# A change to a kernel

A Trainium2 kernel in raw Bass. Each change is traced through the code before it is run; then its result is given, and at the end why.

## The inputs

From the reference program:

~~~python
D_MODEL = 1024
BATCH = 1
SEQ = 1024
DEPTH = 1
CHUNK = 64
HEAD_DIM = 64
RWKV_WIDTH = D_MODEL // 2
ATT_WIDTH = D_MODEL - RWKV_WIDTH
MIX_WIDTH = RWKV_WIDTH + ATT_WIDTH
RWKV_HEADS = RWKV_WIDTH // HEAD_DIM
ATT_HEADS = ATT_WIDTH // HEAD_DIM
KV_HEADS = 2
GROUP = ATT_HEADS // KV_HEADS
KV_WIDTH = KV_HEADS * HEAD_DIM
WINDOW = 128
WINDOW_CHUNKS = WINDOW // CHUNK
DECAY_LORA = 32
ICLR_LORA = 32
VALUE_LORA = 32
GATE_LORA = 96
D_FF = 2816
CONV_WIDTH = 3
N_ATT_COLS = ATT_WIDTH + 2 * KV_WIDTH
N_RWKV_COLS0 = 3 * RWKV_WIDTH + DECAY_LORA + ICLR_LORA + GATE_LORA
N_RWKV_COLS = N_RWKV_COLS0 + VALUE_LORA
N_IN0 = N_ATT_COLS + N_RWKV_COLS0
N_IN = N_ATT_COLS + N_RWKV_COLS
RMS_EPS = 1e-6
LNX_EPS = 64e-5
NEG_INF = -1e30
kernel_name = "hybrid_rwkv7_swa_sink_convffn_adaln"
~~~

The reference program's inputs, by name, type and shape:

~~~text
x: float32 [1, 1024, 1024]
c: float32 [1, 1024]
ada_w: float32 [1, 1024, 6144]
ada_b: float32 [1, 6144]
norm_mix_g: float32 [1, 1024]
norm_ffn_g: float32 [1, 1024]
w_in0: float32 [1024, 2464]
w_in: float32 [0, 1024, 2496]
shift_mu0: float32 [1696]
shift_mu: float32 [0, 1728]
rwkv_w0: float32 [1, 512]
rwkv_w_up: float32 [1, 32, 512]
rwkv_a0: float32 [1, 512]
rwkv_a_up: float32 [1, 32, 512]
rwkv_v0: float32 [0, 512]
rwkv_v_up: float32 [0, 32, 512]
rwkv_g_up: float32 [1, 96, 512]
rwkv_k_k: float32 [1, 512]
rwkv_k_a: float32 [1, 512]
rwkv_r_k: float32 [1, 8, 64]
rwkv_lnx_g: float32 [1, 512]
rwkv_lnx_b: float32 [1, 512]
attn_q_gain: float32 [1, 64]
attn_k_gain: float32 [1, 64]
attn_sinks: float32 [1, 8]
w_out: float32 [1, 1024, 1024]
ffn_w_up: float32 [1, 1024, 5632]
ffn_conv_w: float32 [1, 3, 5632]
ffn_conv_b: float32 [1, 5632]
ffn_w_down: float32 [1, 2816, 1024]
~~~

## The kernel

This version passes the check below. Parts that the changes do not touch are left out, as marked.

~~~python
import math
from contextlib import ExitStack
import numpy as np
import concourse.bass as bass
from concourse import mybir
F32 = mybir.dt.float32
F32R = mybir.dt.float32r
ALU = mybir.AluOpType
ACT = mybir.ActivationFunctionType
AX_X = mybir.AxisListType.X
P = 128
D = 1024
S = 1024
KT = D // P
HALF = 512
# ... lines 16 to 18 left out
NJ = RW // P
FF = 2816
NF = FF // P
NIN = 20
NADA = 48
# ... lines 24 to 32 left out
V_MU, V_ADAB, V_GMIX, V_GFFN = 0, 20, 68, 76
V_GAIN, V_EPS, V_LEPS, V_SINK = 84, 89, 90, 91
V_TINY, V_CONV = 95, 96
V_N = V_CONV + NF * 2 * 4
J_W0, J_A0, J_KK, J_KA, J_RK, J_G, J_B, J_N = 0, 1, 2, 3, 4, 5, 6, 8
C_ID, C_BLK, C_ONE, C_M4, C_OFF1, C_OFF1T, C_LEV, C_RST = 0, 1, 2, 3, 7, 8, 9, 14
C_N = C_RST + 4
# ... lines 40 to 46 stand in the diff
    t = np.arange(P)
    same = (t[:, None] // CH) == (t[None, :] // CH)
    lower = same & (t[:, None] > t[None, :])
    mats = [np.eye(P), same, np.ones((P, P)),
            lower.T, same & (t[:, None] <= t[None, :]), lower, lower]
    offs = []
    for m in (1, 2, 4, 8, 16, 32):
        pair = (t[:, None] // (2 * m)) == (t[None, :] // (2 * m))
        offs.append(pair & ((t[:, None] // m) % 2 == 1) & ((t[None, :] // m) % 2 == 0))
# ... lines 56 to 62 stand in the diff
            if name not in sems:
                sems[name] = ctx.enter_context(nc.semaphore(name))
            return sems[name]
        def wait(eng, name, n):
            eng.wait_ge(sem(name), n + AHEAD.get(name.rstrip("0123456789"), 0))
        def at(name, kb, shape, dt=F32):
            return nc.alloc_sbuf_tensor_at(name, shape, dt, offset=int(kb * 1024))
        projD = nc.dram_tensor("projD", (NIN - NATT, P, S), F32, kind="Internal").ap()
        mixD = nc.dram_tensor("mixD", (KT, P, S), F32, kind="Internal").ap()
        x1D = nc.dram_tensor("x1D", (KT, P, S), F32, kind="Internal").ap()
        A0 = -(-nc.sbuf_base // 32) * 32 / 1024.0
        ctx.enter_context(nc.sbuf_tensor("arena", [P, 206 * 256], F32))
        vec = at("vec", A0 + 0, [P, V_N])
        jv = at("jv", A0 + 2.5, [P, NJ * J_N])
        omu = at("omu", A0 + 1.5, [P, NIN])
# ... lines 78 to 83 stand in the diff
        wlo = at("wlo", A0 + 29, [P, 2, 1024], F32R)
        B = A0 + 37
        HI = at("HI", B, [P, KT, S], F32R)
        LO = at("LO", B + 32, [P, KT, S], F32R)
        X = at("X", B + 64, [P, KT, S])
        adat = at("adat", B + 96, [P, 4, 1024])
        cond = at("cond", B + 112, [P, 1024])
# ... lines 91 to 96 stand in the diff
        actb = at("actb", B + 64, [P, NF, S])
        gu = at("gu", B + 152, [P, 2, S])
        actH = [at(f"actH{k}", A0 + 13 + 4 * k, [P, S], F32R) for k in range(NF)]
        actL = [at(f"actL{k}", B + 64 + 4 * k, [P, S], F32R) for k in range(NF)]
        DW = NF // 2 * P
        draw = [at("draw0", A0 + 3, [P, DW]), at("draw1", B + 157.5, [P, DW])]
        dlo = [at("dlo0", A0 + 3, [P, DW], F32R), at("dlo1", B + 157.5, [P, DW], F32R)]
        dhi = [at("dhi0", B + 163, [P, DW], F32R), at("dhi1", B + 152, [P, DW], F32R)]
# ... lines 105 to 147 left out
        vn = alloc("vn", [P, 2, P])
# ... lines 149 to 151 left out
        ps = ctx.enter_context(nc.psum_tensor("ps", [P, 8, HALF], F32))
        def cm(n, k=1):
            return con[:, n * P:(n + k) * P]
        ident, blk, ones = cm(C_ID), cm(C_BLK), cm(C_ONE)
        def two(b):
            return ps[:, b:b + 2, :].rearrange("p a b -> p (a b)")
        T_OUT, T_UP = NIN, NIN + KT
        block = ctx.enter_context(nc.Block())
        @block.sync
        def _(sp):
            for name, n in AHEAD.items():
# ... lines 163 to 189 stand in the diff
                        load_w(wout, p, p, i * 2 + 1 + p)
# ... lines 191 to 196 stand in the diff
            with sp.Fori(4, 9) as i:
                in_proj(i, store=True)
            in_proj(9, store=True, last=True)
            for p in range(2):
                wait(sp, f"proj_out{p}", 16 * (NIN - NATT) // 2)
# ... lines 202 to 204 left out
            wait(sp, "tile_mm", NIN)
            sp.dma_start(lwa[:, :], projD[0]).then_inc(sem("lora_in"), 16)
            sp.dma_start(lg[:, :], projD[1]).then_inc(sem("lora_in"), 16)
            sp.dma_start(jv[:, :], jvecs).then_inc(sem("jv_in"), 16)
            def load_pair(j):
                sp.dma_start(rkv[:, :, :], projD[bass.ds(j * 3 + 2, 3)].rearrange("a p s -> p a s")).then_inc(sem("rkv_in"), 16)
                sp.dma_start(lw[:, :, :], loraw[j]).then_inc(sem("rkv_in"), 16)
            def store_y(j, hf):
                wait(sp, "y_ready", j * 2 + hf + 1)
                sp.dma_start(mixD[j, :, hf * HALF:(hf + 1) * HALF], half["yo"]).then_inc(sem("y_out"), 16)
# ... lines 215 to 228 left out
            wait(sp, "y_out", 16 * 2 * NJ)
            with sp.Fori(0, KT // 2) as i:
                for p in range(2):
                    wait(sp, "mix_lo_odd" if p else "mix_lo", i)
                    sp.dma_start(mst[:, p, :], mixD[i * 2 + p]).then_inc(sem(f"mix_in{p}"), 16)
            def out_proj(i, last):
                for p in range(2):
                    wait(sp, "x1_made", i * 2 + p - 1)
                    sp.dma_start(xin[:, p, :], xT[i * 2 + p]).then_inc(sem(f"xin_in{p}"), 16)
                for p in range(2):
# ... lines 239 to 242 left out
                    wait(sp, "x1_made", i * 2 + p + 1)
                    sp.dma_start(x1D[i * 2 + p], X[:, bass.ds(i * 2 + p, 1), :].rearrange("p a s -> p (a s)") ).then_inc(sem("x1_store"), 16)
# ... lines 245 to 247 left out
            def load_down(d, hf):
                sp.dma_start(draw[hf][:, :], wdown[d, :, hf * DW:(hf + 1) * DW]).then_inc(sem(f"wd_in{hf}"), 16)
            wait(sp, "rstd", 2)
# ... lines 251 to 258 left out
            with sp.Fori(0, KT - 1) as d:
# ... lines 260 to 263 left out
                sp.dma_start(outT[d], x1in[:, :]).then_inc(sem("out_out"), 16)
                wait(sp, "out_out", d * 16 + 16)
                sp.dma_start(x1in[:, :], x1D[d + 1]).then_inc(sem("x1_in"), 16)
            wait(sp, "y2_made", KT)
            sp.dma_start(outT[KT - 1], x1in[:, :]).then_inc(sem("out_out"), 16)
# ... lines 269 to 304 stand in the diff
                for g in range(4):
                    act.activation(pe_[:, e, g, :], sb_s[:, e, g, :], ACT.Exp, bias=sm[:, e, 1, g:g + 1],
                                   scale=HD ** -0.5, accum_out=sm[:, e, 3, g:g + 1]).then_inc(sem("p_exp"), 1)
                act.activation(sm[:, e, 4, :], sm[:, e, 2, :], ACT.Exp).then_inc(sem("sink_exp"), 1)
            def pt_evac(c, e):
                wait(act, "p_mm", c + 1)
                wait(act, "o_mm", c - 1)
                act.activation(pt[:, e, :, :].rearrange("p a b -> p (a b)"), ps[:, 6, :], ACT.Copy).then_inc(sem("pt"), 1)
            def head_std(t):
                for hf in range(2):
                    wait(act, "qn_mm", t * 2 + hf + 1)
                    wait(act, "qn", t * 2 + hf - 1)
                    act.activation(asd[:, hf, :], ps[:, 4 + hf, :], ACT.Ln, bias=vec[:, V_EPS:V_EPS + 1], scale=1.0 / HD).then_inc(sem("qln"), 1)
                    wait(act, "qln", t * 2 + hf + 1)
                    act.activation(asd[:, hf, :], asd[:, hf, :], ACT.Exp, scale=-0.5).then_inc(sem("qsd"), 1)
            def attn_tile(i, p):
                t = i * 2 + p
                wait(act, "tile_mm", t + 1)
                act.activation(aqkv[:, t, CH:], two(2 * p), ACT.Copy).then_inc(sem("evac"), 1)
                split_hi(p, i * 16 + 32, t + 1)
                for hf in range(2):
                    wait(act, "qn_mm", t * 2 + hf - 1)
                    wait(act, "evac", t + 1)
                    act.activation(asq[:, hf, :], aqkv[:, t, CH + hf * HALF:CH + (hf + 1) * HALF], ACT.Square).then_inc(sem("qsq"), 1)
            def rwkv_tile(i, p):
                wait(act, "tile_mm", i * 2 + p + 1)
                wait(act, f"proj_out{p}", (i - 3) * 16)
                act.activation(pr[:, p, :], two(2 * p), ACT.Copy, scale=omu[:, bass.ds(i * 2 + p, 1)]).then_inc(sem("unmixed"), 1)
                split_hi(p, i * 16 + 32, i * 2 + p + 1)
            wait(act, "omu", 1)
            wait(act, "h_lo", KT // 2)
            wait(act, "h_lo_odd", KT // 2)
# ... lines 337 to 380 left out
            def kk_norm(it):
                wait(act, "kss_mm", it + 1)
                act.activation(h["nrm"], ps[:, 7, :], ACT.Ln, bias=vec[:, V_TINY:V_TINY + 1]).then_inc(sem("kln"), 1)
                wait(act, "kln", it + 1)
                act.activation(h["nrm"], h["nrm"], ACT.Exp, scale=-0.5).then_inc(sem("nrm"), 1)
            def u_evac(it, par, c):
# ... lines 387 to 389 left out
                act.activation(us[r, cp, :], ps[r, 4, 0:P], ACT.Copy).then_inc(sem("u"), 1)
            def y_evac(it, cp):
                wait(act, "y_mm", it * NCP + cp + 1)
                act.activation(h["y"][:, cp * P:(cp + 1) * P], ps[:, 6, 0:P], ACT.Copy).then_inc(sem("y"), 1)
            def y_var(it):
                wait(act, "yc", it + 1)
                act.activation(h["ysq"], h["yc"], ACT.Square).then_inc(sem("ysq"), 1)
                wait(act, "yvar_mm", it + 1)
                act.activation(h["ysq"], ps[:, 6, :], ACT.Ln, bias=vec[:, V_LEPS:V_LEPS + 1], scale=1.0 / HD).then_inc(sem("yln"), 1)
                wait(act, "yln", it + 1)
                act.activation(h["ysq"], h["ysq"], ACT.Exp, scale=-0.5).then_inc(sem("sd"), 1)
            def step(j, par, first=False, last=False):
                it = j * 2 + par
                jn = j if par == 0 else j + 1
                for cp in range(NCP):
                    wait(act, "nat_mm", it * NCP + cp + 1)
                    act.activation(nat[par][:, cp, :, :].rearrange("p a b -> p (a b)"), ps[:, cp, :], ACT.Copy).then_inc(sem("nat"), 1)
# ... lines 407 to 421 left out
                for cp in range(NCP):
                    wait(act, "wd_mm", it * NCP + cp + 1)
                    act.activation(wd_[par][:, cp, :, :].rearrange("p a b -> p (a b)"), ps[:, cp, 0:384], ACT.Copy).then_inc(sem("wd"), 1)
# ... lines 425 to 442 left out
            y_var(2 * NJ - 1)
            with act.Fori(0, KT // 2) as i:
# ... lines 445 to 453 stand in the diff
                act.activation(dhi[hf][:, :], draw[hf][:, :], ACT.Copy).then_inc(sem("down_hi"), 1)
            def act_hi(k0, k1):
                for k in range(k0, k1):
                    wait(act, "act_made", k + 1)
                    act.activation(actH[k][:, :], actb[:, k, :], ACT.Copy).then_inc(sem("act_hi"), 1)
            def up(f, more):
                for p in range(2):
                    wait(act, "tile_mm", T_UP + f * 2 + p + 1)
                    wait(act, "act_made", f)
                    c = V_CONV + (f * 2 + p) * 4
                    act.activation(gu[:, p, :], two(2 * p + 4 * up.par), ACT.Identity,
                                   bias=vec[:, bass.ds(c + 3, 1)], scale=vec[:, bass.ds(c + 2, 1)]).then_inc(sem("conv0"), 1)
# ... lines 466 to 469 left out
                wait(act, "convolved", f * 2 + 1)
                act.activation(gu[:, 0, :], gu[:, 0, :], ACT.Silu).then_inc(sem("silu"), 1)
# ... lines 472 to 478 left out
            wait(act, "wlo_made", T_UP + 2 * NF)
# ... lines 480 to 485 left out
            with act.Fori(1, KT) as d:
                for hf in range(2):
                    down_hi(hf, d * 16 + 16)
# ... lines 489 to 525 stand in the diff
                    w = aqkv[:, t, CH + hf * HALF:CH + (hf + 1) * HALF]
                    dve.scalar_tensor_tensor(out=w, in0=w, scalar=vec[:, bass.ds(V_GAIN + t, 1)], in1=asd[:, hf, :],
# ... lines 528 to 534 stand in the diff
                                         scalar=vec[:, bass.ds(V_MU + i * 2 + p, 1)], in1=pr[:, p, 1:S],
                                         op0=ALU.mult, op1=ALU.add).then_inc(sem("evac"), 1)
            def scores(c, e):
# ... lines 538 to 540 left out
            def softmax_in(c, e):
# ... lines 542 to 547 left out
                dve.scalar_tensor_tensor(out=sm[:, e, 0, :], in0=sm[:, e, 0, :], scalar=HD ** -0.5,
                                         in1=vec[:, V_SINK:V_SINK + 4], op0=ALU.mult, op1=ALU.max).then_inc(sem("s_small"), 1)
                wait(dve, "s_small", c * 3 + 2)
                dve.tensor_tensor(sm[:, e, 2, :], vec[:, V_SINK:V_SINK + 4], sm[:, e, 0, :], ALU.subtract).then_inc(sem("s_small"), 1)
                wait(dve, "s_small", c * 3 + 3)
                dve.tensor_scalar(sm[:, e, 1, :], sm[:, e, 0, :], -1.0, None, ALU.mult).then_inc(sem("s_nmax"), 1)
            def attn_round(rnd, c):
# ... lines 555 to 559 left out
                wait(dve, "v_mm", rnd + 1)
                wait(dve, "o_mm", c)
                dve.tensor_copy(vn[:, :, :], ps[:, 7, 0:2 * P].rearrange("p (a b) -> p a b", b=P)).then_inc(sem("vn"), 1)
            def probs(c, e):
                wait(dve, "p_exp", c * 4 + 4)
                wait(dve, "sink_exp", c + 1)
                dve.tensor_tensor(sm[:, e, 3, :], sm[:, e, 3, :], sm[:, e, 4, :], ALU.add).then_inc(sem("den"), 1)
# ... lines 567 to 570 left out
            def o_evac(c):
                wait(dve, "o_mm", c + 1)
                dve.tensor_copy(aqkv[:, 0:4, bass.ds(c * CH + CH, CH)], ps[:, 7, 256:512].rearrange("p (a b) -> p a b", b=CH)).then_inc(sem("o_ev"), 1)
            ada4(0, 0)
            ada4(0, 1)
            wait(dve, "h_lo", KT // 2)
            wait(dve, "h_lo_odd", KT // 2)
# ... lines 578 to 597 left out
            with dve.Fori(5, NIN // 2) as i:
                full_round(i, i * 2 - 8)
            for c in (12, 14):
                attn_round(c // 2, c)
                probs(c, 0)
# ... lines 603 to 609 stand in the diff
                wait(dve, f"proj_out{p}", 16 * (NIN - NATT) // 2)
            wait(dve, "o_out", 64)
            dve.memset(sh[:, :, :], 0.0).then_inc(sem("sh_zero"), 1)
# ... lines 613 to 621 left out
            def rows(j, hf):
# ... lines 623 to 628 left out
            def decay_sum(it):
                wait(dve, "lora_ev", it * 3 + 1)
                dve.tensor_tensor_scan(h["cs"], cm(C_RST, 4), h["sg"], 0.0, ALU.mult, ALU.add).then_inc(sem("cs"), 1)
            def k_scaled(it, j, hf):
# ... lines 633 to 635 left out
                dve.tensor_scalar(omka[:, :], jcol(j, J_KA), -1.0, 1.0, ALU.mult, ALU.add).then_inc(sem("km_parts"), 1)
                wait(dve, "km_parts", it * 3 + 1)
                dve.tensor_scalar(h["km"], h["aa"], jcol(j, J_KA), omka[:, 0:1], ALU.mult, ALU.add).then_inc(sem("km_parts"), 1)
# ... lines 639 to 651 left out
            def keep(it, j, par):
# ... lines 653 to 655 left out
                dve.scalar_tensor_tensor(out=g2[par][:, :], in0=h["bon"], scalar=jcol(j, J_B), in1=h["gg"], op0=ALU.add, op1=ALU.mult).then_inc(sem("kept"), 1)
                dve.tensor_copy(pend[par][:, :], pb[:, :].rearrange("p (c t) -> p c t", t=65)[:, :, 64]).then_inc(sem("kept"), 1)
            def state(it, par, c):
                wait(dve, "s_mm", it * 8 + c + 1)
                for hh in range(2):
                    d = slice(64 * hh, 64 * hh + 64)
                    dve.scalar_tensor_tensor(out=sh[d, c + 1, d], in0=sh[d, c, d], scalar=pend[par][d, c:c + 1],
                                             in1=ps[d, 5, d], op0=ALU.mult, op1=ALU.add).then_inc(sem("s"), 1)
# ... lines 664 to 754 left out
            y_centre(2 * NJ - 1)
            output(2 * NJ - 1)
            output2(2 * NJ - 1, 1)
# ... lines 758 to 772 stand in the diff
                    u = two(2 * p + 4 * par)
                    wait(dve, "conv0", f * 2 + p + 1)
                    dve.scalar_tensor_tensor(out=gu[:, p, 1:S], in0=u[:, 0:S - 1], scalar=vec[:, bass.ds(c + 1, 1)],
                                             in1=gu[:, p, 1:S], op0=ALU.mult, op1=ALU.add).then_inc(sem("conv1"), 1)
                    wait(dve, "conv1", f * 2 + p + 1)
                    dve.scalar_tensor_tensor(out=gu[:, p, 2:S], in0=u[:, 0:S - 2], scalar=vec[:, bass.ds(c, 1)],
                                             in1=gu[:, p, 2:S], op0=ALU.mult, op1=ALU.add).then_inc(sem("convolved"), 1)
                wait(dve, "silu", f + 1)
                wait(dve, "convolved", f * 2 + 2)
# ... lines 782 to 789 left out
            wait(dve, "h_lo", KT)
# ... lines 791 to 800 left out
            def y2(d, p):
                wait(dve, "down_mm", d * 2 + 2)
                wait(dve, "x1_in", d * 16 + 16)
                dve.scalar_tensor_tensor(out=x1in[:, :], in0=two(2 * p), scalar=mod[:, bass.ds(40 + d, 1)],
                                         in1=x1in[:, :], op0=ALU.mult, op1=ALU.add).then_inc(sem("y2_made"), 1)
# ... lines 806 to 810 left out
            with dve.Fori(0, KT // 2 - 1) as i:
                down_tile(i * 2 + 1, 1)
                down_tile(i * 2 + 2, 0)
            y2(KT - 1, 1)
        @block.gpsimd
# ... lines 816 to 822 stand in the diff
                    wait(pool, "qn", 10)
                    pool.tensor_copy(stg[:, e, 0:256].rearrange("p (a b) -> p a b", b=CH), aqkv[:, 0:4, bass.ds(CH + (c + e) * CH, CH)]).then_inc(sem("staged"), 1)
                    pool.tensor_copy(stg[:, e, 256:384], aqkv[:, 4, bass.ds((c + e) * CH, P)]).then_inc(sem("staged"), 1)
                    pool.tensor_copy(stg[:, e, 384:512], aqkv[:, 5, bass.ds((c + e) * CH, P)]).then_inc(sem("staged"), 1)
            def split_lo(p, n):
                wait(pool, "whi_made", n)
                pool.tensor_tensor(wlo[:, p, :], wraw[:, p, :], whi[:, p, :].bitcast(F32), ALU.subtract).then_inc(sem("wlo_made"), 1)
# ... lines 830 to 838 left out
            with pool.Fori(5, NIN // 2 + 1) as i:
                split_lo(0, i * 2 + 1)
                wait(pool, "v_mm", i - 4)
                stage(i * 2 - 8)
                split_lo(1, i * 2 + 2)
            wait(pool, "v_mm", 7)
            stage(14)
            wait(pool, "o_out", 64)
            wait(pool, "con_in", 16)
# ... lines 848 to 870 left out
            def step(j, par, last=False):
# ... lines 872 to 876 left out
                for g in range(2):
                    g4 = slice(4 * g, 4 * g + 4)
                    wait(pool, "x0a", it * 4 + 2 * g + 2)
                    pool.tensor_tensor(Xi[:, g4, :], Xi[:, g4, :], ident.unsqueeze(1).to_broadcast([P, 4, P]), ALU.add).then_inc(sem("x0"), 1)
                    pool.tensor_tensor(XiT[:, g4, :], XiT[:, g4, :], ident.unsqueeze(1).to_broadcast([P, 4, P]), ALU.add).then_inc(sem("x0"), 1)
# ... lines 882 to 892 left out
            with pool.Fori(0, KT // 2) as i:
                wait(pool, "mix_hi", i * 2 + 1)
                pool.tensor_tensor(LO[:, i * 2, :], mst[:, 0, :], HI[:, i * 2, :].bitcast(F32), ALU.subtract).then_inc(sem("mix_lo"), 1)
            with pool.Fori(0, KT // 2) as i:
                for p in range(2):
                    split_lo(p, T_OUT + 2 + i * 2 + p + 1)
            lo_rows(1)
            with pool.Fori(0, NF - 1) as i:
                for p in range(2):
                    split_lo(p, T_UP + 2 + i * 2 + p + 1)
            for k in range(0, NF, 2):
                wait(pool, "act_hi", k + 1)
                pool.tensor_tensor(actL[k][:, :], actb[:, k, :], actH[k][:, :].bitcast(F32), ALU.subtract).then_inc(sem("act_lo"), 1)
# ... lines 906 to 931 stand in the diff
                    wait(pe, "qsd", t * 2 + hf - 1)
                    pe.matmul(ps[:, 4 + hf, :], blk, asq[:, hf, :], start=True, stop=True).then_inc(sem("qn_mm"), 1)
            def in_tile(t, p, **kw):
                wait(pe, "wlo_made", t + 1)
                wait(pe, "evac", t - 1)
                tile(p, 2 * p, **kw)
            def s_and_v(rnd, c):
                wait(pe, "staged", c * 3 + 6)
                wait(pe, "s_ev", c)
                wait(pe, "vn", rnd)
                wait(pe, "o_ev", c)
                for g in range(2):
                    r = slice(64 * g, 64 * g + 64)
                    for e in range(2):
                        for pp in range(2):
                            last = pe.matmul(ps[:, 4 + g, (2 * e + pp) * P:(2 * e + pp + 1) * P], stg[r, e, pp * P:(pp + 1) * P], stg[r, e, 256:384],
                                             start=(e == 0 and pp == 0), stop=True, skip_group_check=True)
# ... lines 949 to 951 left out
                last.then_inc(sem("v_mm"), 1)
# ... lines 953 to 958 left out
            def pv(rnd, c, e):
                wait(pe, "pt", c + 1)
                wait(pe, "vn", rnd + 1)
                wait(pe, "o_ev", c)
                for g in range(2):
# ... lines 964 to 973 stand in the diff
                head_sums(i * 2 - 1)
                in_tile(i * 2 + 1, 1)
                head_sums(i * 2)
            in_tile(6, 0)
            in_tile(7, 1)
            with pe.Fori(4, NIN // 2) as i:
# ... lines 980 to 996 left out
            wait(pe, "evac", NIN)
# ... lines 998 to 1005 left out
            def u_mm(it, par, c):
# ... lines 1007 to 1013 left out
                pe.matmul(ps[r, 4, 0:P], wd_[par][:, cp, 0, r], sh[:, c, :], start=False, stop=True, skip_group_check=True).then_inc(sem("u_mm"), 1)
            def s_mm(it, par, c):
# ... lines 1016 to 1019 left out
                pe.matmul(ps[:, 5, 0:P], nat[par][r, cp, 2, :], us[r, cp, :], start=False, stop=True, skip_group_check=True).then_inc(sem("s_mm"), 1)
# ... lines 1021 to 1167 left out
                s_mm(end, 1, c)
            for cp in range(NCP):
                y_mm(end, 1, cp)
# ... lines 1171 to 1196 stand in the diff
                    hf, kk = k // (NF // 2), k % (NF // 2)
                    if kk == 0:
                        wait(pe, "down_lo", d * 2 + hf + 1)
                    if first:
                        wait(pe, "act_lo_odd" if k % 2 else "act_lo", k // 2 + 1)
                    wh, wl = dhi[hf][:, kk * P:(kk + 1) * P], dlo[hf][:, kk * P:(kk + 1) * P]
                    for n, (w, rows) in enumerate(((wh, actH), (wh, actL), (wl, actH))):
# ... lines 1204 to 1208 left out
            wait(pe, "convolved", 2 * NF - 2)
# ... lines 1210 to 1214 left out
def kernel(**inputs):
# ... lines 1216 to 1218 left out
    A = {k: np.asarray(v) for k, v in inputs.items()}
    def tiles(w):
        k, n = w.shape
        return np.ascontiguousarray(w.reshape(k // P, P, n // P, P).transpose(2, 1, 0, 3).reshape(n // P, P, k))
    def cols(v):
        return np.ascontiguousarray(v.reshape(-1, P).T)
# ... lines 1225 to 1239 left out
    win = tiles(np.concatenate(parts, axis=1))
# ... lines 1241 to 1250 left out
    vecs = np.concatenate([mu, cols(A["ada_b"][0]), cols(A["norm_mix_g"][0]), cols(A["norm_ffn_g"][0]),
                           *[np.tile(A["attn_q_gain"][0], 2)[:, None]] * 4, np.tile(A["attn_k_gain"][0], 2)[:, None],
                           full(RMS_EPS), full(LNX_EPS), scol, full(1e-30), conv], axis=1)
    assert vecs.shape[1] == V_N
    loraw = np.zeros((NJ, P, 2, P), np.float32)
    for j in range(NJ):
        c = slice(j * P, (j + 1) * P)
        loraw[j, 0:DL, 0] = A["rwkv_w_up"][0][:, c]
        loraw[j, DL:DL + IL, 0] = A["rwkv_a_up"][0][:, c]
        loraw[j, 0:GL, 1] = A["rwkv_g_up"][0][:, c]
    jn = [A["rwkv_w0"][0], A["rwkv_a0"][0], A["rwkv_k_k"][0], A["rwkv_k_a"][0], A["rwkv_r_k"][0].reshape(-1),
          A["rwkv_lnx_g"][0], A["rwkv_lnx_b"][0], np.zeros(RW, np.float32)]
    jvecs = np.ascontiguousarray(np.stack(jn, axis=-1).reshape(NJ, P, J_N).transpose(1, 0, 2).reshape(P, NJ * J_N))
    wo = A["w_out"][0]
    wo = np.concatenate([wo[:RW], wo[RW:][qcols]], axis=0)
# ... lines 1266 to 1273 stand in the diff
        "wout": tiles(wo), "wup": tiles(up), "wdown": tiles(A["ffn_w_down"][0]),
    }
    nc = _bacc.Bacc("TRN2", target_bir_lowering=False, num_devices=1)
    aps = {}
    for name, a in arrays.items():
        aps[name] = nc.dram_tensor(name, a.shape, _mybir.dt.from_np(a.dtype), kind="ExternalInput").ap()
    aps["outT"] = nc.dram_tensor("outT", (KT, P, S), F32, kind="ExternalOutput").ap()
# ... lines 1281 to 1284 left out
~~~

## The check

Each version is built for the chip and then run in the instruction-level simulator with its race detector on. The run must end, and the outputs must be finite and agree with the reference within bounds. A version can fail by a data race, a semaphore race, a deadlock, NaN or inf, wrong values, a read of memory that it has not written, or a refusal by the build. The simulator fills memory that was never written with NaN and refuses most reads of bytes that still belong to an earlier tile.

## Change 1, to the kernel above

~~~diff
--- before.py
+++ after.py
@@ -40,7 +40,7 @@
 AHEAD = {
     "evac": 2, "x1_made": 2, "act_made": 2, "y2_made": 2, "mix_lo": 1, "mix_lo_odd": 1, "ada_used": 4, "convolved": 4,
     "o_ev": 2, "o_mm": 2, "p_mm": 2, "pt": 2, "qn": 2, "qn_mm": 2, "qsd": 2, "s_ev": 2, "s_qk": 2,
-    "v_mm": 2, "vn": 1, "proj_out": 1, "y_out": 1,
+    "v_mm": 2, "vn": 1, "shift": 2, "proj_out": 1, "y_out": 1,
     "y_mm": 8,
 }
 def constants():
@@ -56,7 +56,7 @@
     mats += [offs[0], offs[0].T] + offs[1:]
     reset = np.tile((np.arange(HALF) % CH != 0)[None, :], (P, 1))
     return np.concatenate([m.astype(np.float32) for m in mats] + [reset.astype(np.float32)], axis=1)
-def build(nc, xT, condb, adaw, vecs, consts, win, loraw, jvecs, wout, wup, wdown, outT):
+def build(nc, xT, condc, condb, adaw0, adaw, vecs, consts, win, loraw, jvecs, wout, wup, wdown, outT):
     with ExitStack() as ctx:
         sems = {}
         def sem(name):
@@ -78,6 +78,8 @@
         mod = at("mod", A0 + 1.75, [P, NADA])
         modA = at("modA", A0 + 2, [P, 2 * KT])
         omka = at("omka", A0 + 2.25, [P, 1])
+        ccol = at("ccol", A0 + 2.375, [P, KT])
+        sbias = at("sbias", A0 + 2.4375, [P, KT])
         con = at("con", A0 + 3, [P, C_N * P])
         wraw = at("wraw", A0 + 13, [P, 2, 1024])
         whi = at("whi", A0 + 21, [P, 2, 1024], F32R)
@@ -91,6 +93,7 @@
         junk = at("junk", B + 116, [P, 1024])
         sqt = at("sqt", B + 120, [P, 2, S])
         rstd = at("rstd", B + 128, [P, S])
+        sqa = at("sqa", B + 132, [P, S])
         pr = at("pr", B + 136, [P, 2, S])
         mst = at("mst", B + 96, [P, 2, S])
         xin = at("xin", B + 104, [P, 2, S])
@@ -163,27 +166,32 @@
                 for full in ((name + "0", name + "1") if name.endswith("_out") and name != "y_out" else (name,)):
                     sp.sem_inc(sem(full), n)
             sp.dma_start(vec[:, :], vecs).then_inc(sem("vec_in"), 16)
-            sp.dma_start(cond[:, :], condb).then_inc(sem("cond_in"), 16)
-            def load_ada(col, s):
-                wait(sp, "ada_used", col - 3)
-                sp.dma_start(adat[:, s, :], adaw[col]).then_inc(sem(f"ada_in{s}"), 16)
+            sp.dma_start(ccol[:, :], condc).then_inc(sem("ccol_in"), 16)
             for t in range(KT):
                 sp.dma_start(X[:, t, :], xT[t]).then_inc(sem(f"x_in{t}"), 16)
                 if t == 3:
-                    sp.dma_start(con[:, :], consts).then_inc(sem("con_in"), 16)
-            with sp.Fori(0, 4) as i:
+                    sp.dma_start(con[:, 0:3 * P], consts[:, 0:3 * P]).then_inc(sem("sums_in"), 16)
+            for s in range(4):
+                sp.dma_start(adat[:, s, :], adaw0[s]).then_inc(sem(f"ada_in{s}"), 16)
+            for p in range(2):
+                sp.dma_start(wraw[:, p, :], win[p]).then_inc(sem(f"w_in{p}"), 16)
+            with sp.Fori(1, 4) as i:
                 for s in range(4):
-                    load_ada(i * 4 + s, s)
+                    wait(sp, "ada_mm", i * 4 + s - 3)
+                    sp.dma_start(adat[:, s, :], adaw0[i * 4 + s]).then_inc(sem(f"ada_in{s}"), 16)
+            sp.dma_start(cond[:, :], condb).then_inc(sem("cond_in"), 16)
+            sp.dma_start(con[:, 3 * P:], consts[:, 3 * P:]).then_inc(sem("con_in"), 16)
+            def load_ada(n, s):
+                wait(sp, "ada_used", n - 3)
+                sp.dma_start(adat[:, s, :], adaw[n]).then_inc(sem(f"ada_in{s}"), 16)
             def load_w(src, tile, p, n):
                 wait(sp, "wlo_made", n)
                 sp.dma_start(wraw[:, p, :], src[tile]).then_inc(sem(f"w_in{p}"), 16)
-            for p in range(2):
-                sp.dma_start(wraw[:, p, :], win[p]).then_inc(sem(f"w_in{p}"), 16)
             def in_proj(i, ada=False, store=False, last=False):
                 for p in range(2):
                     if ada:
                         for s in range(4):
-                            load_ada(16 + i * 8 + 4 * p + s, s)
+                            load_ada(i * 8 + 4 * p + s, s)
                     if not last:
                         load_w(win, i * 2 + 2 + p, p, i * 2 + 1 + p)
                     else:
@@ -191,6 +199,7 @@
                     if store:
                         wait(sp, "evac", i * 2 + 1 + p)
                         sp.dma_start(projD[i * 2 + p - NATT], pr[:, p, :]).then_inc(sem(f"proj_out{p}"), 16)
+            wait(sp, "ada_mm", 2 * KT)
             with sp.Fori(0, 3) as i:
                 in_proj(i, ada=True)
             in_proj(3, ada=True, store=True)
@@ -269,36 +278,45 @@
             wait(sp, "out_out", 16 * KT)
         @block.scalar
         def _(act):
+            def squares():
+                for t in range(KT):
+                    wait(act, f"x_in{t}", 16)
+                    if t >= 2:
+                        wait(act, "sq_sum", t - 1)
+                    act.activation(sqt[:, t % 2, :], X[:, t, :], ACT.Square).then_inc(sem("sq"), 1)
+            def squares1(i, p):
+                wait(act, "x1_made", i * 2 + p - 1)
+                wait(act, "sq_sum", KT + i * 2 + p - 3)
+                act.activation(sqt[:, p, :], X[:, i * 2 + p - 2, :], ACT.Square).then_inc(sem("sq"), 1)
             def norm(n):
-                for t in range(KT):
-                    if n == 0:
-                        wait(act, f"x_in{t}", 16)
-                    else:
-                        wait(act, "x1_made", t + 1)
-                    if t >= 2:
-                        wait(act, "ssq_mm", n * KT + t - 1)
-                    act.activation(sqt[:, t % 2, :], X[:, t, :], ACT.Square).then_inc(sem("sq"), 1)
-                wait(act, "ssq_mm", n * KT + KT)
+                wait(act, "ssq_mm", n + 1)
                 act.activation(rstd[:, :], two(4), ACT.Ln, bias=vec[:, V_EPS:V_EPS + 1], scale=1.0 / D).then_inc(sem("rms_ln"), 1)
                 wait(act, "rms_ln", n + 1)
                 act.activation(rstd[:, :], rstd[:, :], ACT.Exp, scale=-0.5).then_inc(sem("rstd"), 1)
                 if n == 1:
                     wait(act, "tile_mm", T_UP)
+                shift = 24 * n
                 for t in range(KT):
-                    wait(act, "h_made", n * KT + t + 1)
-                    act.activation(HI[:, t, :], X[:, t, :], ACT.Copy).then_inc(sem("h_hi"), 1)
+                    wait(act, "h_scaled", n * KT + t + 1)
+                    bias = mod[:, shift + t:shift + t + 1]
+                    act.activation(HI[:, t, :], X[:, t, :], ACT.Identity, bias=bias).then_inc(sem("h_hi"), 1)
+                    act.activation(X[:, t, :], X[:, t, :], ACT.Identity, bias=bias).then_inc(sem("h_made"), 1)
             def split_hi(p, nth, tiles_before):
                 wait(act, f"w_in{p}", nth)
                 wait(act, "tile_mm", tiles_before)
                 act.activation(whi[:, p, :], wraw[:, p, :], ACT.Copy).then_inc(sem("whi_made"), 1)
+            wait(act, "ccol_in", 16)
+            act.activation(ccol[:, :], ccol[:, :], ACT.Silu).then_inc(sem("ccol"), 1)
+            act.preload_act_table_set("natural_log_exp_and_others")
+            wait(act, "vec_in", 16)
+            squares()
+            for p in range(2):
+                wait(act, f"w_in{p}", 16)
+                act.activation(whi[:, p, :], wraw[:, p, :], ACT.Copy).then_inc(sem("whi_made"), 1)
+            norm(0)
             wait(act, "cond_in", 16)
             act.activation(cond[:, :], cond[:, :], ACT.Silu).then_inc(sem("cond"), 1)
             act.preload_act_table_set("natural_log_exp_and_others")
-            wait(act, "vec_in", 16)
-            norm(0)
-            for p in range(2):
-                wait(act, f"w_in{p}", 16)
-                act.activation(whi[:, p, :], wraw[:, p, :], ACT.Copy).then_inc(sem("whi_made"), 1)
             def exps(c, e):
                 wait(act, "s_nmax", c + 1)
                 wait(act, "p_mm", c - 1)
@@ -445,9 +463,14 @@
                 for p in range(2):
                     wait(act, f"mix_in{p}", i * 16 + 16)
                     act.activation(HI[:, i * 2 + p, :], mst[:, p, :], ACT.Copy).then_inc(sem("mix_hi"), 1)
-            with act.Fori(0, KT // 2) as i:
+            for p in range(2):
+                split_hi(p, 16 * (NIN // 2) + 32, T_OUT + p + 1)
+            for i in range(1, KT // 2):
                 for p in range(2):
+                    squares1(i, p)
                     split_hi(p, 16 * (NIN // 2) + i * 16 + 32, T_OUT + i * 2 + p + 1)
+            squares1(KT // 2, 0)
+            squares1(KT // 2, 1)
             norm(1)
             def down_hi(hf, n):
                 wait(act, f"wd_in{hf}", n)
@@ -489,37 +512,41 @@
         @block.vector
         def _(dve):
             def lo_row(n, t):
-                wait(dve, "h_hi", n * KT + t + 1)
+                wait(dve, "h_made", n * KT + t + 1)
                 dve.tensor_tensor(LO[:, t, :], X[:, t, :], HI[:, t, :].bitcast(F32), ALU.subtract).then_inc(sem("h_lo_odd"), 1)
-            def norm(n):
-                sc, sh_, gain = (8, 0, V_GMIX) if n == 0 else (32, 24, V_GFFN)
-                dve.scalar_tensor_tensor(out=modA[:, n * KT:(n + 1) * KT], in0=mod[:, sc:sc + KT], scalar=1.0,
-                                         in1=vec[:, gain:gain + KT], op0=ALU.add, op1=ALU.mult).then_inc(sem("modA"), 1)
-                wait(dve, "rstd", n + 1)
-                wait(dve, "modA", n + 1)
-                for t in range(KT):
-                    dve.scalar_tensor_tensor(out=X[:, t, :], in0=X[:, t, :], scalar=modA[:, n * KT + t:n * KT + t + 1],
-                                             in1=rstd[:, :], op0=ALU.mult, op1=ALU.mult).then_inc(sem("h_scaled"), 1)
-                    wait(dve, "h_scaled", n * KT + t + 1)
-                    dve.tensor_scalar(X[:, t, :], X[:, t, :], mod[:, sh_ + t:sh_ + t + 1], None, ALU.add).then_inc(sem("h_made"), 1)
-                    if t >= 2 and t % 2 == 0:
-                        lo_row(n, t - 1)
-                lo_row(n, KT - 1)
+            def scaled_row(n, t):
+                dve.scalar_tensor_tensor(out=X[:, t, :], in0=X[:, t, :], scalar=modA[:, n * KT + t:n * KT + t + 1],
+                                         in1=rstd[:, :], op0=ALU.mult, op1=ALU.mult).then_inc(sem("h_scaled"), 1)
+                if t >= 2 and t % 2 == 0:
+                    lo_row(n, t - 1)
+            def add_squares(t, p):
+                wait(dve, "sq", t + 1)
+                wait(dve, "sq_sum", t)
+                dve.tensor_tensor(sqa[:, :], sqa[:, :], sqt[:, p, :], ALU.add).then_inc(sem("sq_sum"), 1)
+            dve.memset(sqa[:, :], 0.0).then_inc(sem("sq_zero"), 1)
             wait(dve, "vec_in", 16)
             dve.tensor_scalar(omu[:, :], vec[:, V_MU:V_MU + NIN], -1.0, 1.0, ALU.mult, ALU.add).then_inc(sem("omu"), 1)
+            dve.tensor_scalar(sbias[:, :], vec[:, V_ADAB + KT:V_ADAB + 2 * KT], 1.0, None, ALU.add).then_inc(sem("sbias"), 1)
+            wait(dve, "sq_zero", 1)
+            for t in range(KT):
+                add_squares(t, t % 2)
+            wait(dve, "sbias", 1)
+            for t in range(KT):
+                wait(dve, "ada_mm", 2 * t + 2)
+                dve.scalar_tensor_tensor(out=modA[:, t:t + 1], in0=ps[:, 6 + t % 2, 0:1], scalar=sbias[:, t:t + 1],
+                                         in1=vec[:, V_GMIX + t:V_GMIX + t + 1], op0=ALU.add, op1=ALU.mult).then_inc(sem("modA"), 1)
+                dve.tensor_tensor(mod[:, t:t + 1], ps[:, 6 + t % 2, 1:2], vec[:, V_ADAB + t:V_ADAB + t + 1], ALU.add).then_inc(sem("shift"), 1)
+                if t == 0:
+                    wait(dve, "rstd", 1)
+                wait(dve, "modA", t + 1)
+                scaled_row(0, t)
+            lo_row(0, KT - 1)
             wait(dve, "cond", 1)
-            def ada(col, s, nth):
+            def ada(n, s, nth):
                 wait(dve, f"ada_in{s}", nth)
-                wait(dve, "ada_used", col)
+                wait(dve, "ada_used", n)
                 dve.scalar_tensor_tensor(out=junk[:, :], in0=adat[:, s, :], scalar=1.0, in1=cond[:, :], op0=ALU.mult,
-                                         op1=ALU.mult, accum_out=mod[:, bass.ds(col, 1)]).then_inc(sem("ada_used"), 1)
-            with dve.Fori(0, 4) as i:
-                for s in range(4):
-                    ada(i * 4 + s, s, i * 16 + 16)
-            wait(dve, "ada_used", 16)
-            dve.tensor_tensor(mod[:, 0:16], mod[:, 0:16], vec[:, V_ADAB:V_ADAB + 16], ALU.add).then_inc(sem("mod"), 1)
-            wait(dve, "mod", 1)
-            norm(0)
+                                         op1=ALU.mult, accum_out=mod[:, bass.ds(n + 2 * KT, 1)]).then_inc(sem("ada_used"), 1)
             def head_norm(t):
                 for hf in range(2):
                     wait(dve, "qsd", t * 2 + hf + 1)
@@ -528,7 +555,7 @@
                                              op0=ALU.mult, op1=ALU.mult).then_inc(sem("qn"), 1)
             def ada4(i, p):
                 for s in range(4):
-                    ada(16 + i * 8 + 4 * p + s, s, 64 + i * 32 + 16 * p + 16)
+                    ada(i * 8 + 4 * p + s, s, 64 + i * 32 + 16 * p + 16)
             def mix(i, p):
                 wait(dve, "unmixed", i * 2 + p + 1 - NATT)
                 dve.scalar_tensor_tensor(out=pr[:, p, 1:S], in0=two(2 * p)[:, 0:S - 1],
@@ -603,7 +630,7 @@
                 probs(c + 1, 1)
                 o_evac(c)
                 o_evac(c + 1)
-            wait(dve, "ada_used", NADA)
+            wait(dve, "ada_used", NADA - 2 * KT)
             dve.tensor_tensor(mod[:, 16:48], mod[:, 16:48], vec[:, V_ADAB + 16:V_ADAB + 48], ALU.add).then_inc(sem("mod"), 1)
             wait(dve, "tile_mm", NIN)
             for p in range(2):
@@ -758,15 +785,26 @@
             with dve.Fori(0, KT // 2) as i:
                 wait(dve, "mix_hi", i * 2 + 2)
                 dve.tensor_tensor(LO[:, i * 2 + 1, :], mst[:, 1, :], HI[:, i * 2 + 1, :].bitcast(F32), ALU.subtract).then_inc(sem("mix_lo_odd"), 1)
+            dve.memset(sqa[:, :], 0.0).then_inc(sem("sq_zero"), 1)
+            wait(dve, "sq_zero", 2)
+            def residual(i, p):
+                wait(dve, "tile_mm", T_OUT + i * 2 + p + 1)
+                wait(dve, f"xin_in{p}", i * 16 + 16)
+                dve.scalar_tensor_tensor(out=X[:, i * 2 + p, :], in0=two(2 * p), scalar=mod[:, bass.ds(16 + i * 2 + p, 1)],
+                                         in1=xin[:, p, :], op0=ALU.mult, op1=ALU.add).then_inc(sem("x1_made"), 1)
             with dve.Fori(0, KT // 2) as i:
                 for p in range(2):
-                    wait(dve, "tile_mm", T_OUT + i * 2 + p + 1)
-                    wait(dve, f"xin_in{p}", i * 16 + 16)
-                    dve.scalar_tensor_tensor(out=X[:, i * 2 + p, :], in0=two(2 * p), scalar=mod[:, bass.ds(16 + i * 2 + p, 1)],
-                                             in1=xin[:, p, :], op0=ALU.mult, op1=ALU.add).then_inc(sem("x1_made"), 1)
+                    residual(i, p)
+                    add_squares(KT + i * 2 + p, p)
+            wait(dve, "mod", 1)
+            dve.scalar_tensor_tensor(out=modA[:, KT:2 * KT], in0=mod[:, 32:40], scalar=1.0,
+                                     in1=vec[:, V_GFFN:V_GFFN + KT], op0=ALU.add, op1=ALU.mult).then_inc(sem("modA"), 1)
             wait(dve, "x1_store", 16 * KT)
-            wait(dve, "mod", 2)
-            norm(1)
+            wait(dve, "modA", KT + 1)
+            wait(dve, "rstd", 2)
+            for t in range(KT):
+                scaled_row(1, t)
+            lo_row(1, KT - 1)
             def up(f, par):
                 for p in range(2):
                     c = V_CONV + (f * 2 + p) * 4
@@ -816,7 +854,7 @@
         def _(pool):
             def lo_rows(n):
                 for t in range(0, KT, 2):
-                    wait(pool, "h_hi", n * KT + t + 1)
+                    wait(pool, "h_made", n * KT + t + 1)
                     pool.tensor_tensor(LO[:, t, :], X[:, t, :], HI[:, t, :].bitcast(F32), ALU.subtract).then_inc(sem("h_lo"), 1)
             def stage(c):
                 for e in range(2):
@@ -906,26 +944,26 @@
         @block.tensor
         def _(pe):
             def ssq(n):
-                for t in range(KT):
-                    wait(pe, "sq", n * KT + t + 1)
+                wait(pe, "sq_sum", n * KT + KT)
+                for hf in range(2):
+                    last = pe.matmul(ps[:, 4 + hf, :], ones, sqa[:, hf * HALF:(hf + 1) * HALF], start=True, stop=True)
+                last.then_inc(sem("ssq_mm"), 1)
+            def tile_k(p, b, k):
+                wh, wl = whi[:, p, k * P:(k + 1) * P], wlo[:, p, k * P:(k + 1) * P]
+                for n, (w, rows) in enumerate(((wh, HI), (wh, LO), (wl, HI))):
                     for hf in range(2):
-                        last = pe.matmul(ps[:, 4 + hf, :], ones, sqt[:, t % 2, hf * HALF:(hf + 1) * HALF], start=(t == 0), stop=(t == KT - 1))
-                    last.then_inc(sem("ssq_mm"), 1)
-            def tile(p, b, k0=0, k1=KT, ready=None):
+                        last = pe.matmul(ps[:, b + hf, :], w, rows[:, k, hf * HALF:(hf + 1) * HALF],
+                                         start=(k == 0 and n == 0), stop=(k == KT - 1 and n == 2))
+                if k == KT - 1:
+                    last.then_inc(sem("tile_mm"), 1)
+            def first_tiles(even, odd, n):
+                for k in range(KT):
+                    wait(pe, odd if k % 2 else even, n + k // 2 + 1)
+                    for p in range(2):
+                        tile_k(p, 2 * p, k)
+            def tile(p, b, k0=0, k1=KT):
                 for k in range(k0, k1):
-                    if ready is not None:
-                        ready(k)
-                    wh, wl = whi[:, p, k * P:(k + 1) * P], wlo[:, p, k * P:(k + 1) * P]
-                    for n, (w, rows) in enumerate(((wh, HI), (wh, LO), (wl, HI))):
-                        for hf in range(2):
-                            last = pe.matmul(ps[:, b + hf, :], w, rows[:, k, hf * HALF:(hf + 1) * HALF],
-                                             start=(k == 0 and n == 0), stop=(k == KT - 1 and n == 2))
-                if k1 == KT:
-                    last.then_inc(sem("tile_mm"), 1)
-            def rows_ready(even, odd, n):
-                def ready(k):
-                    wait(pe, odd if k % 2 else even, n + k // 2 + 1)
-                return ready
+                    tile_k(p, b, k)
             def head_sums(t):
                 for hf in range(2):
                     wait(pe, "qsq", t * 2 + hf + 1)
@@ -964,10 +1002,21 @@
                     last = pe.matmul(ps[64 * g:64 * g + 64, 7, 256:512], vn[:, e, 64 * g:64 * g + 64],
                                      pt[:, e, 2 * g:2 * g + 2, :].rearrange("p a b -> p (a b)"), start=True, stop=True, skip_group_check=True)
                 last.then_inc(sem("o_mm"), 1)
+            wait(pe, "sums_in", 16)
+            ssq(0)
+            wait(pe, "ccol", 1)
+            with pe.Fori(0, 4) as i:
+                for s in range(4):
+                    wait(pe, f"ada_in{s}", i * 16 + 16)
+                    if s % 2 == 0:
+                        wait(pe, "shift", i * 2 + s // 2 - 1)
+                    for k in range(KT):
+                        last = pe.matmul(ps[:, 6 + s // 2, s % 2:s % 2 + 1], adat[:, s, k * P:(k + 1) * P], ccol[:, k:k + 1],
+                                         start=(k == 0), stop=(k == KT - 1), skip_group_check=True)
+                    last.then_inc(sem("ada_mm"), 1)
+            wait(pe, "wlo_made", 2)
+            first_tiles("h_lo", "h_lo_odd", 0)
             wait(pe, "con_in", 16)
-            ssq(0)
-            in_tile(0, 0, ready=rows_ready("h_lo", "h_lo_odd", 0))
-            in_tile(1, 1)
             head_sums(0)
             with pe.Fori(1, 3) as i:
                 in_tile(i * 2, 0)
@@ -1171,26 +1220,28 @@
             y_mean(end)
             y_var(end)
             wait(pe, "y_ready", 2 * NJ)
-            def out_tile(i, p, **kw):
+            def out_tile(i, p):
                 wait(pe, "wlo_made", T_OUT + i * 2 + p + 1)
                 wait(pe, "x1_made", i * 2 + p - 1)
-                tile(p, 2 * p, **kw)
-            out_tile(0, 0, ready=rows_ready("mix_lo", "mix_lo_odd", 0))
-            out_tile(0, 1)
+                tile(p, 2 * p)
+            wait(pe, "wlo_made", T_OUT + 2)
+            first_tiles("mix_lo", "mix_lo_odd", 0)
             with pe.Fori(1, KT // 2) as i:
                 out_tile(i, 0)
                 out_tile(i, 1)
             ssq(1)
-            def up_tiles(i, first=False):
-                for par in range(2):
-                    for p in range(2):
-                        f = i * 2 + par
-                        wait(pe, "wlo_made", T_UP + f * 2 + p + 1)
-                        wait(pe, "convolved", f * 2 + p - 3)
-                        tile(p, 2 * p + 4 * par, ready=rows_ready("h_lo", "h_lo_odd", KT // 2) if first and par == 0 and p == 0 else None)
-            up_tiles(0, True)
+            def up_tiles(i, par):
+                for p in range(2):
+                    f = i * 2 + par
+                    wait(pe, "wlo_made", T_UP + f * 2 + p + 1)
+                    wait(pe, "convolved", f * 2 + p - 3)
+                    tile(p, 2 * p + 4 * par)
+            wait(pe, "wlo_made", T_UP + 2)
+            first_tiles("h_lo", "h_lo_odd", KT // 2)
+            up_tiles(0, 1)
             with pe.Fori(1, NF // 2) as i:
-                up_tiles(i)
+                up_tiles(i, 0)
+                up_tiles(i, 1)
             def down_tile(d, p, first=False):
                 wait(pe, "y2_made", d - 1)
                 for k in range(NF):
@@ -1266,8 +1317,10 @@
     up = A["ffn_w_up"][0].reshape(D, 2, NF, P).transpose(0, 2, 1, 3).reshape(D, 2 * FF)
     arrays = {
         "xT": np.ascontiguousarray(A["x"][0].T).reshape(KT, P, S),
+        "condc": cols(A["c"][0]),
         "condb": np.ascontiguousarray(np.broadcast_to(A["c"], (P, D))),
-        "adaw": np.ascontiguousarray(A["ada_w"][0].T).reshape(NADA, P, D),
+        "adaw0": tiles(A["ada_w"][0][:, :2 * D].reshape(D, 2, KT, P)[:, ::-1].transpose(0, 2, 1, 3).reshape(D, 2 * D)),
+        "adaw": np.ascontiguousarray(A["ada_w"][0][:, 2 * D:].T).reshape(NADA - 2 * KT, P, D),
         "vecs": np.ascontiguousarray(vecs.astype(np.float32)),
         "consts": constants(),
         "win": win, "loraw": loraw, "jvecs": jvecs,
~~~

### Trace

1. Hunks in order.
- `AHEAD` gains `"shift": 2`.
- `build` gains `condc`, `adaw0`.
- New SBUF `ccol` (A0+2.375), `sbias` (A0+2.4375), `sqa` (B+132).
- SP: loads `ccol`, splits the `con` load into `sums_in` and `con_in`, loads 16 `adaw0` tiles gated by `ada_mm`, moves the first `wraw` loads and `cond` load, renumbers `load_ada`, adds `wait(sp, "ada_mm", 2 * KT)`.
- ACT: `squares`, `squares1`, `norm` now adds the shift (`h_hi`, `h_made`); `ccol` Silu; the out-projection loop is unrolled with `squares1`.
- DVE: `add_squares` into `sqa` (`sq_sum`, `sq_zero`), `modA` and `mod[:, 0:8]` from PSUM banks 6 and 7 (`modA`, `shift`), renumbered `ada`, `residual` followed by `add_squares`.
- POOL: `lo_rows` waits on `h_made`.
- PE: `ssq` from `sqa`, `tile_k`, `first_tiles`, ada matmuls into banks 6 and 7.
- Host: `condc`, `adaw0`, shortened `adaw`.

2. Space. `omka` starts at 2304 bytes and takes 4. `ccol` takes 2432 to 2464, `sbias` 2496 to 2528, `jv` starts at 2560. `sqa` takes B+132 to B+136 KiB, between `rstd` and `pr`. It lies inside `actb` (B+64 to B+152), which is written only after the up tiles, and these follow `ssq(1)`. The allocations of lines 105 to 147 are left out.

3. First norm. ACT `squares` for t=0,1 needs only `x_in`; t=2 waits `sq_sum` 1, t=7 waits 6, which frees `sqt[:, t % 2]`. DVE `add_squares(t)` waits `sq` t+1 and `sq_sum` t; `sq_zero` 1 orders the memset before it. PE `ssq(0)` waits `sq_sum` 8 and `sums_in` (`ones` is block 2 of the first three), and `norm(0)` waits `ssq_mm` 1. The counts meet.

4. Ada matmuls. Tile n=4i+s raises `ada_mm` to n+1 and writes bank 6+s//2, column s%2. The host order makes tile 2t the scale and 2t+1 the shift of t, so DVE step t reads bank 6+t%2 after `ada_mm` 2t+2. PE pair u=2i+s//2 waits `shift` u-1+2=u+1 against a start of 2: u=0,1 pass, u=2 needs one real increment, the second read of t=0. u=7 needs six, t=5, also bank 7. The `start=True` of column 1 clears bits only, after column 0 is finished; the Trainium skill, "PSUM — Partial Sum Buffer", states that the data stays. The `modA` read of the bank precedes the `shift` instruction on the FIFO DVE queue and carries no wait of its own from PE; a strict detector could question this, so it stays possible.

5. SP refills: slot s of round i waits `ada_mm` 4i+s-3, the tile that last used the slot (i=1,s=0: 1; i=3,s=3: 12). PE needs `shift`, DVE needs `rstd` at t=0 only after issuing `shift`, and `rstd` needs ACT past the `w_in` loads, which SP issues before the gated loop. No cycle forms. `wait(sp, "ada_mm", 2 * KT)` frees `adat` for `load_ada`, and `ada4` counts start at 64+16=80, the fifth load per slot.

6. ACT `norm(0)` reads `bias = mod[:, t]`, written by the DVE `shift` instruction, and waits only `h_scaled` t+1, raised by a later DVE instruction. That later instruction waits `modA` t+1, not `shift`. The order rests on in-order completion on DVE and is possible ground for a report, not certain. The in-place second activation on `X[:, t, :]` follows a read by the same engine, a write after read with no wait between.

7. Second norm, ACT side. `sq` and `sq_sum` stand at 8; neither is in `AHEAD`. `squares1(i, p)` squares row r=2i+p-2. It waits `x1_made` 2i+p-1=r+1 real increments (the helper adds the start of 2), and `sq_sum` 8+r-1. It raises `sq` to 9+r. The first call is `squares1(1, 0)`, r=0, and it stands after `for p in range(2): split_hi(p, ..., T_OUT + p + 1)`, which waits `tile_mm` T_OUT+1 and T_OUT+2.

8. Second norm, DVE side. Trip i=0, p=0: `residual(0, 0)` waits `tile_mm` T_OUT+1, raises `x1_made` to 1 real. Then `add_squares(8, 0)` waits `sq` 9. Does ACT reach `squares1(1, 0)`? It needs `tile_mm` T_OUT+2. `first_tiles("mix_lo", ...)` finishes both tiles after `wlo_made` T_OUT+2 with no wait on `x1_made`, so that count arrives. The two splits also need `w_in`; SP loads tile T_OUT+2+p after the split of T_OUT+p by the `load_w` pattern, but lines 239 to 242 are left out.

9. ACT order continued: `squares1(1,0)` r=0, then `split_hi(0, ..., T_OUT+3)`, then `squares1(1,1)` r=1, then `split_hi(1, ..., T_OUT+4)`. In general row r is squared, then ACT waits `tile_mm` T_OUT+r+3, the out tile r+2. That tile needs `wlo_made` T_OUT+r+3 and `x1_made` r+1. For r=0: the split came before the loop, and `x1_made` 1 is set. Tile 2 completes. DVE adds row 0, makes row 1, ACT squares row 1 (`sq_sum` 8 met). Tile 3 needs `x1_made` 2: met. For r=2: `residual(1,0)` needs tile 2 and `xin_in0` 32; `squares1(2,0)` waits `sq_sum` 9. For r=5: ACT waits T_OUT+8, tile 7, which needs `x1_made` 6 and the split made after r=3. All met. Rows 6, 7 follow with `sq_sum` 13, 14.

10. SP in `out_proj(i)`: `xin` loads wait `x1_made` 2i+p-1; per p the weight load precedes `wait(sp, "x1_made", i * 2 + p + 1)`. For i=0, row 1 needs `add_squares(8)`, which needs ACT past `split_hi(1, ...)`, hence the p=1 weight load of `out_proj(0)`. In the printed order SP waits `x1_made` 1 at p=0 (met without ACT), then reaches p=1's left-out lines, then waits 2. For i=1: row 2 needs the add of row 1, needing ACT past `split_hi(0, ..., T_OUT+3)`, whose `w_in0` load comes in `out_proj(1)` p=0, after `x1_made` 2. Row 1 is made before that add, so SP proceeds. The chain closes on the printed order.

11. `sqa` memset the second time: the last reader under that name was `ssq(0)`, ordered through `rstd` and `ada_mm`. The first add waits `sq_zero` 2. `mst`, `xin`, `sqt` do not overlap `sqa`. `mod` now has one increment, and the wait is 1. `modA` reaches 9=KT+1.

12. `ssq(1)` writes banks 4,5 after `sq_sum` 16. `norm(1)` writes `HI` after `tile_mm` T_UP. `first_tiles` writes banks 0 to 3 after `h_lo`, which follows every `residual` read. `up_tiles(0, 1)` writes banks 4,5 after tiles that depend on `rstd`. Banks 6,7 are last read before `h_scaled` 8, ahead of attention. `cond` is guarded by `cond_in` and `cond`. POOL's `con_in` wait and PE's remain.

13. Values: `(ps + bias + 1) * gain` equals the old `modA`; `LO = (X+shift) - HI` after `h_made`. The `adaw0` reshape reverses the two halves and interleaves, matching step 4. A one-column fp32 matmul is used; the Trainium skill does not say it is refused.

14. Weighing. No certain fault appears, and the semaphore chains of steps 5, 9 and 10 close. The riskiest access is ACT's read of `mod[:, t]`, closed only by `wait(act, "h_scaled", n * KT + t + 1)` on a later DVE instruction, with the in-place `X` write of step 6 second. A data race report is the leading alternative; the forecast is a pass.

Verdict before the run: it passes the check (chance of passing: 62 in 100).

### Result

The version passed the check.

## Why change 1 passed

A near version failed with a data race:

~~~text
PsumBankConflict: PSUM bank conflict (core 0): DVE READ(ps) and the earlier PE WRITE(ps) both use PSUM bank 6, partitions 0-31, and nothing orders them: the earlier instruction is PE instruction #27 and engine DVE is only synchronized with PE instructions through #18.
Prior Instruction I-4393 :  PE Matmult out=[dt.float32@ps_set:R[PE_tmp_4391][[4096, 128], [1, 1]]] in=[dt.float32@ccol_55_set:[[8, 128], [1, 1]], dt.float32@adat_64_set+3072:[[4096, 128], [1, 128]]] start_tensor_calc=True stop_tensor_calc=False tile_size=(128, 128) tile_position=(0, 0) 
[cut]
~~~

From that version to this one (the hunks that bear on the fault; 2 others are left out):

~~~diff
--- before.py
+++ after.py
@@ -41,5 +41,5 @@
     "evac": 2, "x1_made": 2, "act_made": 2, "y2_made": 2, "mix_lo": 1, "mix_lo_odd": 1, "ada_used": 4, "convolved": 4,
     "o_ev": 2, "o_mm": 2, "p_mm": 2, "pt": 2, "qn": 2, "qn_mm": 2, "qsd": 2, "s_ev": 2, "s_qk": 2,
-    "v_mm": 2, "vn": 1, "proj_out": 1, "y_out": 1,
+    "v_mm": 2, "vn": 1, "shift": 2, "proj_out": 1, "y_out": 1,
     "y_mm": 8,
 }
@@ -531,11 +531,12 @@
             for t in range(KT):
                 add_squares(t, t % 2)
-            wait(dve, "rstd", 1)
             wait(dve, "sbias", 1)
             for t in range(KT):
                 wait(dve, "ada_mm", 2 * t + 2)
-                dve.scalar_tensor_tensor(out=modA[:, t:t + 1], in0=ps[:, 6, 2 * t:2 * t + 1], scalar=sbias[:, t:t + 1],
+                dve.scalar_tensor_tensor(out=modA[:, t:t + 1], in0=ps[:, 6 + t % 2, 0:1], scalar=sbias[:, t:t + 1],
                                          in1=vec[:, V_GMIX + t:V_GMIX + t + 1], op0=ALU.add, op1=ALU.mult).then_inc(sem("modA"), 1)
-                dve.tensor_tensor(mod[:, t:t + 1], ps[:, 6, 2 * t + 1:2 * t + 2], vec[:, V_ADAB + t:V_ADAB + t + 1], ALU.add).then_inc(sem("shift"), 1)
+                dve.tensor_tensor(mod[:, t:t + 1], ps[:, 6 + t % 2, 1:2], vec[:, V_ADAB + t:V_ADAB + t + 1], ALU.add).then_inc(sem("shift"), 1)
+                if t == 0:
+                    wait(dve, "rstd", 1)
                 wait(dve, "modA", t + 1)
                 scaled_row(0, t)
@@ -1008,6 +1009,8 @@
                 for s in range(4):
                     wait(pe, f"ada_in{s}", i * 16 + 16)
+                    if s % 2 == 0:
+                        wait(pe, "shift", i * 2 + s // 2 - 1)
                     for k in range(KT):
-                        last = pe.matmul(ps[:, 6, bass.ds(i * 4 + s, 1)], adat[:, s, k * P:(k + 1) * P], ccol[:, k:k + 1],
+                        last = pe.matmul(ps[:, 6 + s // 2, s % 2:s % 2 + 1], adat[:, s, k * P:(k + 1) * P], ccol[:, k:k + 1],
                                          start=(k == 0), stop=(k == KT - 1), skip_group_check=True)
                     last.then_inc(sem("ada_mm"), 1)
~~~

The riskiest new code is the ada matmuls, which PE writes into PSUM while DVE reads earlier results.

In the near version all 16 results went to columns of bank 6, `ps[:, 6, bass.ds(i * 4 + s, 1)]`. DVE step t=0 was ordered against these matmuls only by `ada_mm` 2, while PE went on writing other columns of that bank. The message fits this. Two `ssq(0)` matmuls plus two tiles of 8 make 18, and #27 is the first matmul of tile s=3 (`adat_64_set+3072`, `start_tensor_calc=True`).

The deciding rule comes from the Trainium skill, "PSUM — Partial Sum Buffer", and the message agrees with it. Two engines on one bank and quadrant collide even at disjoint columns, and the reader can get wrong data.

The passing version alternates banks. Pair u=2i+s//2 writes `ps[:, 6 + s // 2, s % 2:s % 2 + 1]`, and DVE step t reads bank `6 + t % 2`. Reuse is gated by `wait(pe, "shift", i * 2 + s // 2 - 1)` with `"shift": 2`. Pair u needs u-1 real increments, so DVE step u-2, the last reader of that bank, is done. Pair 2 needs one increment and pair 7 needs six. `wait(dve, "ada_mm", 2 * t + 2)` orders the other direction.

The trace in hindsight. Step 4 decided it: its banks and `shift` counts match the code. Step 1 says that the 16 `adaw0` loads are gated by `ada_mm`, but the first four have no such wait and only the 12 refills do. Step 14 ranked ACT's read of `mod` as riskiest, while the near failure lies in the banks of step 4. Step 12 omits that `up_tiles(0, 1)` also writes banks 6 and 7 at p=1.

Steps 2, 8 and 10 rested on left-out lines: the allocations and the weight loads of `out_proj`.

The pass settles three doubts for the checker: the `modA` read covered by `shift`, the `mod` read covered by `h_scaled`, and the in-place `X` activation. It also shows that the build accepts the one-column matmul. Their behaviour on a chip is not run.

To carry over. When small matmul results move into PSUM columns that another engine reads while PE keeps producing, check the ordering by bank and quadrant, not by column. The next PE write to a bank and quadrant must be ordered after the other engine's last read of that bank and quadrant, here by a wait on a semaphore raised after that read, counted with its starting value.
